# A change to a kernel

A Trainium2 kernel in Tile. Each change is traced through the code before it is run; then its result is given, and at the end why.

## The inputs

From the reference program:

~~~python
D_MODEL = 1024
BATCH = 1
SEQ = 256
DEPTH = 1
MEM_LEN = 256
CHUNK = 64
ML_HEADS = 4
ML_DV = D_MODEL // ML_HEADS
ML_DQK = ML_DV // 2
ML_QK_W = ML_HEADS * ML_DQK
ML_V_W = ML_HEADS * ML_DV
GDN_DK = 128
GDN_DV = 128
GDN_QK_HEADS = D_MODEL // GDN_DK
GDN_V_HEADS = 2 * GDN_QK_HEADS
GDN_QK_W = GDN_QK_HEADS * GDN_DK
GDN_V_W = GDN_V_HEADS * GDN_DV
GDN_CONV_CH = 2 * GDN_QK_W + GDN_V_W
CONV_K = 4
XA_HEADS = 4
XA_DH = D_MODEL // XA_HEADS
N_EXPERTS = 32
TOP_K = 4
D_EXPERT = D_MODEL
SWIGLU_LIMIT = 7.0
SWIGLU_ALPHA = 1.702
MOE_BLOCK = 256
DN_ALPHA = (2 * DEPTH) ** 0.25
DN_BETA = (8 * DEPTH) ** -0.25
LN_EPS = 1e-5
RMS_EPS = 1e-6
IN_SPLITS = (ML_QK_W, ML_QK_W, ML_V_W, ML_V_W, 2 * ML_HEADS,
             GDN_CONV_CH, GDN_V_W, GDN_V_HEADS, GDN_V_HEADS, D_MODEL, D_MODEL)
IN_W = sum(IN_SPLITS)
kernel_name = 'hybrid_mlstm_gdn_xattn_moe_deepnorm'
~~~

The reference program's inputs, by name, type and shape:

~~~text
x: float32 [1, 256, 1024]
mem: float32 [1, 256, 1024]
ln_in_g: float32 [1024]
ln_in_b: float32 [1024]
w_in: float32 [1, 1024, 11304]
ml_gate_bias: float32 [1, 8]
ml_norm_g: float32 [1, 1024]
gdn_conv_w: float32 [1, 4, 4096]
gdn_a_log: float32 [1, 16]
gdn_dt_bias: float32 [1, 16]
gdn_norm_g: float32 [1, 128]
w_branch_ml: float32 [1, 1024, 1024]
w_branch_gdn: float32 [1, 2048, 1024]
w_mix_out: float32 [1, 1024, 1024]
ln1_g: float32 [1, 1024]
ln1_b: float32 [1, 1024]
xa_wq: float32 [1, 1024, 1024]
xa_wk: float32 [1, 1024, 1024]
xa_wv: float32 [1, 1024, 1024]
xa_wo: float32 [1, 1024, 1024]
ln2_g: float32 [1, 1024]
ln2_b: float32 [1, 1024]
w_router: float32 [1, 1024, 32]
b_router: float32 [1, 32]
w_gu: float32 [1, 32, 1024, 2048]
b_gu: float32 [1, 32, 2048]
w_dn: float32 [1, 32, 1024, 1024]
b_dn: float32 [1, 32, 1024]
ln3_g: float32 [1, 1024]
ln3_b: float32 [1, 1024]
~~~

## The kernel

This version passes the check below. Parts that the changes do not touch are left out, as marked.

~~~python
from contextlib import ExitStack
import concourse.bass as bass
import concourse.tile as tile
from concourse import mybir
from concourse._compat import with_exitstack
F32 = mybir.dt.float32
F32R = mybir.dt.float32r
BF16 = mybir.dt.bfloat16
I32 = mybir.dt.int32
U32 = mybir.dt.uint32
AF = mybir.ActivationFunctionType
OP = mybir.AluOpType
AX = mybir.AxisListType
PSUM = bass.MemoryType.PSUM
DRAM = bass.MemoryType.DRAM
S = 256
D = 1024
KT = 8
CH = 64
NCH = S // CH
HQ = 8
HV = 16
MH = 4
NE = 32
# ... lines 25 to 31 stand in the diff
MQ0, MK0, MV0, MO0, MIF0 = 0, 512, 1024, 2048, 3072
CV0, GZ0, GA0, GM0, GG0 = 3080, 7176, 9224, 9256, 10280
class Block:
    def __init__(self, w2d, r0, c0, x, tm=False, first=True, last=True, evac=None, before=None, after=None):
        self.w2d, self.r0, self.c0, self.x, self.tm = w2d, r0, c0, x, tm
        self.first, self.last, self.evac, self.before, self.after = first, last, evac, before, after
        self.ps = None
@with_exitstack
def tile_layer(ctx: ExitStack, tc: tile.TileContext, A, out, stop=None):
    nc = tc.nc
    x2 = A["x"][0]
    mem2 = A["mem"][0]
    w_in = A["w_in"][0]
    ctx.enter_context(tc.manual_schedule())
    const = ctx.enter_context(tc.tile_pool(name="const", bufs=1))
    keep = ctx.enter_context(tc.tile_pool(name="keep", bufs=1))
    dram = ctx.enter_context(tc.tile_pool(name="dram", bufs=1, space=DRAM))
    pctx = ctx.enter_context(ExitStack())
    psum = pctx.enter_context(tc.tile_pool(name="psum", bufs=1, space=PSUM))
# ... lines 51 to 58 stand in the diff
    def ps_proj(name):
        return psum.tile([128, 512], F32, name=name, tag="pp", bufs=3)
    def ps_misc(name):
        return psum.tile([128, 512], F32, name=name, tag="pt", bufs=5)
    def a1(shape, dt, name):
        return act1.tile(shape, dt, name=name, tag="a1")
    def a2(shape, dt, name):
        return act2.tile(shape, dt, name=name, tag="a2")
    def t2(shape, name, dt=F32):
        return tmp.tile(shape, dt, name=name, tag="t2")
    def bcast_row(dst, ap1d):
        nc.gpsimd.dma_start(dst, bass.AP(tensor=ap1d.tensor, offset=ap1d.offset, ap=[[0, 128], [1, D]]))
    def dump(t):
        nc.sync.dma_start(out[0].rearrange("(t p) d -> p t d", p=128), t)
    blocks = []
    sides = []
    def load(b):
        b.raw = wpool.tile([128, KT, 256], F32, name="w_raw", tag="w_raw", bufs=2)
        for kh in range(2):
            r0 = b.r0 + kh * 512
            nc.sync.dma_start(b.raw[:, 4 * kh:4 * kh + 4],
                              b.w2d[r0:r0 + 512, b.c0:b.c0 + 256].rearrange("(k p) c -> p k c", p=128))
        b.hi, b.lo = [], []
    def split_part(b, c):
        if b.tm:
# ... lines 84 to 91 stand in the diff
        b.lo.append(lo)
    def half(b, c):
        xh, xl = b.x
        if b.ps is None:
            if b.last:
                b.ps = ps_proj("ps_proj").rearrange("p (c t) -> p c t", c=2)
            else:
                b.ps = [ps_proj("ps_proj0")[:, :256], ps_proj("ps_proj1")[:, :256]]
        cs = slice(c * 128, (c + 1) * 128)
        o = b.ps[c] if isinstance(b.ps, list) else b.ps[:, c]
        for k in range(KT):
            st, sp = b.first and k == 0, b.last and k == KT - 1
            if b.tm:
                wh, wl = b.hi[k // 4][:, k % 4], b.lo[k // 4][:, k % 4]
                nc.tensor.matmul(o, xh[:, k, cs], wh, start=st, stop=False, skip_group_check=True)
                nc.tensor.matmul(o, xh[:, k, cs], wl, start=False, stop=False, skip_group_check=True)
                nc.tensor.matmul(o, xl[:, k, cs], wh, start=False, stop=sp, skip_group_check=True)
            else:
                wh, wl = b.hi[c][:, k], b.lo[c][:, k]
                nc.tensor.matmul(o, wh, xh[:, k], start=st, stop=False, skip_group_check=True)
                nc.tensor.matmul(o, wh, xl[:, k], start=False, stop=False, skip_group_check=True)
                nc.tensor.matmul(o, wl, xh[:, k], start=False, stop=sp, skip_group_check=True)
# ... lines 114 to 119 left out
    def drain(g):
        if g in sides:
            for _ in g:
# ... lines 123 to 131 left out
    def run_blocks(seq, ahead=()):
# ... lines 133 to 136 left out
        for i, b in enumerate(seq):
            for c in range(2):
                if c == 0:
# ... lines 140 to 143 left out
                    while len(b.hi) < 2:
                        split_part(b, len(b.hi))
                nb = get(i + 1)
                if nb is not None and len(nb.hi) == c:
                    split_part(nb, c)
                if c == 0 and b.before:
                    b.before()
# ... lines 151 to 160 left out
    def evac_now(gen):
        for _ in gen:
            pass
    ident = const.tile([128, 128], F32, name="ident")
    imj = const.tile([128, 128], F32, name="imj")
    nc.gpsimd.iota(imj, pattern=[[1, 128]], base=0, channel_multiplier=-1, allow_small_or_imprecise_dtypes=True)
    nc.vector.tensor_scalar(ident, imj, 0.0, None, op0=OP.is_equal)
    ones = const.tile([128, 128], F32, name="ones")
    nc.vector.memset(ones, 1.0)
# ... lines 170 to 173 left out
    mt = a1([128, 2, D], F32, "mem_t")
    for t in range(2):
        nc.sync.dma_start(mt[:, t], mem2[t * 128:(t + 1) * 128])
    hres = keep.tile([128, 2, D], F32, name="hres")
    gb_in = a2([128, 2, D], F32, "ln_in_gb")
    bcast_row(gb_in[:, 0], A["ln_in_g"])
    bcast_row(gb_in[:, 1], A["ln_in_b"])
    def ln_norm(gb, mv, split_t=False):
        sd = sm.tile([128, 2], F32, name="ln_sd")
        nc.scalar.activation(sd, mv[:, :, 1], AF.Sqrt, bias=eps_ln)
        rs = sm.tile([128, 2], F32, name="ln_rs")
        nc.vector.reciprocal(rs, sd)
        for t in range(2):
            nc.vector.scalar_tensor_tensor(hres[:, t], hres[:, t], mv[:, t, 0:1], gb[:, 0], op0=OP.subtract, op1=OP.mult)
            nc.vector.scalar_tensor_tensor(hres[:, t], hres[:, t], rs[:, t:t + 1], gb[:, 1], op0=OP.mult, op1=OP.add)
            yield
    def transpose_split(src, hi, lo):
        for kp in range(KT // 2):
            ps = ps_misc("ps_tr").rearrange("p (k t) -> p k t", k=2)
            for k in range(2):
                for t in range(2):
                    nc.tensor.transpose(ps[:, k, t * 128:(t + 1) * 128],
                                        src[:, t, (2 * kp + k) * 128:(2 * kp + k + 1) * 128], ident)
            nc.scalar.copy(hi[:, 2 * kp:2 * kp + 2], ps)
            nc.vector.tensor_sub(lo[:, 2 * kp:2 * kp + 2], ps, hi[:, 2 * kp:2 * kp + 2])
            yield
    def small_params():
# ... lines 201 to 207 left out
        def col(dst, ap, off, n, step):
            nc.gpsimd.dma_start(dst, bass.AP(tensor=ap.tensor, offset=ap.offset + off, ap=[[step, n], [1, 1]]))
        col(rb[0:4, 0:1], A["ml_gate_bias"], 0, 4, 1)
        col(rb[64:68, 0:1], A["ml_gate_bias"], 4, 4, 1)
        for par in range(2):
            col(rb[96 + 8 * par:104 + 8 * par, 0:1], A["gdn_dt_bias"], par, 8, 2)
            col(rb[96 + 8 * par:104 + 8 * par, 1:2], A["gdn_a_log"], par, 8, 2)
        P["cw_r"] = t2([128, 128], "cw_r")
        nc.gpsimd.dma_start(P["cw_r"], A["gdn_conv_w"][0].rearrange("j (t c) -> (j t) c", c=128))
        P["ng_r"] = t2([9, 128], "ng_r")
        nc.gpsimd.dma_start(P["ng_r"][0:8], A["ml_norm_g"][0].rearrange("(t c) -> t c", c=128))
        nc.gpsimd.dma_start(P["ng_r"][8:9], A["gdn_norm_g"])
# ... lines 220 to 226 left out
    nc.vector.tensor_scalar(mask128, imj, 0.0, NEG, op0=OP.is_lt, op1=OP.mult)
    mask_t = mk_pool.tile([128, CH], F32, name="mask_t")
    mask_n = mk_pool.tile([128, CH], F32, name="mask_n")
    for par in range(2):
        q = slice(par * 64, par * 64 + 64)
        nc.vector.tensor_scalar(mask_t[q], imj[q, par * 64:par * 64 + 64], 0.0, NEG, op0=OP.is_lt, op1=OP.mult)
        nc.vector.tensor_scalar(mask_n[q], imj[q, par * 64:par * 64 + 64], 0.0, NEG, op0=OP.is_ge, op1=OP.mult)
    sel_m = mk_pool.tile([MH, MH, 128], F32, name="sel_m")
    nc.vector.tensor_copy(sel_m, ident[:MH, :MH][:, :, None].to_broadcast([MH, MH, 128]))
    sel_p = a2([16, HQ, 2, 64], F32, "sel_p")
    r16 = mk_pool.tile([16, 2, HQ], F32, name="r16")
    nc.vector.tensor_copy(r16, ident[:16, :16].rearrange("r (p h) -> r p h", p=2))
# ... lines 239 to 258 left out
    C = {}
    def gen_ln_in():
        st = sm.tile([128, 2, 2, 6], F32, name="ln_st0")
        mv = sm.tile([128, 2, 2], F32, name="ln_mv0")
        for t in range(2):
            for i in range(2):
                nc.vector.bn_stats(st[:, t, i], hres[:, t, i * 512:(i + 1) * 512])
# ... lines 266 to 268 left out
        yield from transpose_split(hres, hT_hi, hT_lo)
    def ev_xk(u):
        def f(ps):
            nc.scalar.copy(kT_sp[:, 2 * u:2 * u + 2], ps)
# ... lines 273 to 277 left out
    def gen_rows():
        fac = mk_pool.tile([128, 1], F32, name="fac")
        nc.scalar.activation(fac, P["rb"][:, 1:2], AF.Exp)
        nc.vector.tensor_scalar(fac, fac, -1.0, None, op0=OP.mult)
        rb = P["rb"]
        nc.scalar.copy(wsm_hi, wsm)
        nc.vector.tensor_sub(wsm_lo, wsm, wsm_hi)
        pv = ps_misc("ps_vec")
        nc.tensor.transpose(pv[:, 0:128], P["cw_r"], ident)
        nc.tensor.transpose(pv[:, 128:137], P["ng_r"], ident[:9, :9])
# ... lines 288 to 292 left out
        ps = ps_misc("ps_small")
# ... lines 294 to 365 left out
    def gen_decay():
# ... lines 367 to 371 left out
        for hp in range(4):
# ... lines 373 to 377 left out
            gc = gcol[:, :, 0, hs].rearrange("p c h -> p h c")
# ... lines 379 to 404 left out
    def ev_k(u, is_q):
        def f(ps):
# ... lines 407 to 430 left out
            for hh in range(2):
# ... lines 432 to 434 left out
                for c in range(NCH):
                    nc.scalar.activation(kdt[g][:, h0 + hh, c], pk[:, c], AF.Copy,
                                         scale=C["edec"][:, c, 2 * u + hh:2 * u + hh + 1])
# ... lines 438 to 460 left out
    def gen_inv():
# ... lines 462 to 469 left out
        am, xm, t1, xmt = inv1[:, 0], inv1[:, 1], inv2[:, 0], inv2[:, 1]
# ... lines 471 to 474 left out
        for _ in range(4):
# ... lines 476 to 499 left out
        for _ in range(IY):
            yield
        for hf in range(2):
# ... lines 503 to 512 left out
            for par in range(2):
                p0 = par * 64
                py = ps_misc("ps_y").rearrange("p (m i) -> p m i", i=32)
# ... lines 516 to 539 left out
    def gen_scan():
# ... lines 541 to 544 left out
        for c in range(NCH):
            V = {}
            def key_state(g):
# ... lines 548 to 553 left out
                t1 = t2([128, 4, 128], "sc_t")
# ... lines 555 to 632 left out
    M = {}
    def ev_mqk(u):
        def f(ps):
            if "qk" not in M:
                M["qk"] = a1([128, 2, MH, S], F32, "mqk")
            nc.scalar.activation(M["qk"][:, u // 2, 2 * (u % 2):2 * (u % 2) + 2], ps, AF.Copy,
                                 scale=1.0 if u < 2 else 128.0 ** -0.5)
# ... lines 640 to 650 left out
    def gen_mlstm():
# ... lines 652 to 655 left out
        def scores(hd):
            pa = ps_misc("ps_crow")
            nc.tensor.matmul(pa[:, :S], sel_m[:, hd], mc, start=True, stop=True)
            pb = ps_misc("ps_ms")
# ... lines 660 to 669 left out
        def values(hd):
# ... lines 671 to 683 left out
            for t in range(2):
                nc.scalar.activation(hm[:, t, hd * 256:(hd + 1) * 256], pn[:, t], AF.Copy, scale=v4[:, 0, hd, t:t + 1])
            jk = t2([128, 256], "ml_j")
            for t in range(2):
                nc.scalar.activation(jk, hm[:, t, hd * 256:(hd + 1) * 256], AF.Square, accum_out=v4[:, 1, hd, t:t + 1])
# ... lines 689 to 696 left out
        nc.scalar.activation(v4[:, 2], v4[:, 1], AF.Sqrt, bias=eps_rms, scale=1.0 / 256.0)
        nc.vector.reciprocal(v4[:, 2], v4[:, 2])
        for hd in range(MH):
            for t in range(2):
                hh = hm[:, t, hd * 256:(hd + 1) * 256]
                nc.vector.tensor_scalar(hh, hh, v4[:, 2, hd, t:t + 1], None, op0=OP.mult)
# ... lines 703 to 710 left out
    def ev_mo(u):
        def f(ps):
            drain(M["gen"])
            if "hT" not in M:
                M["hT"] = (a1([128, KT, S], F32R, "hmT_hi"), a1([128, KT, S], F32R, "hmT_lo"))
            hi, lo = M["hT"]
# ... lines 717 to 721 left out
            for k in range(2):
                for t in range(2):
                    nc.tensor.transpose(p[:, k, t * 128:(t + 1) * 128],
                                        hm[:, t, (2 * u + k) * 128:(2 * u + k + 1) * 128], ident)
            for k in range(2):
                nc.vector.scalar_tensor_tensor(sg[:, k], p[:, k], ng[:, 2 * u + k:2 * u + k + 1], sg[:, k],
                                               op0=OP.mult, op1=OP.mult)
            ks = slice(2 * u, 2 * u + 2)
            nc.scalar.copy(hi[:, ks], sg)
            nc.vector.tensor_sub(lo[:, ks], sg, hi[:, ks])
# ... lines 732 to 739 left out
    og = []
    def ev_gz(u):
        def f(ps):
            drain(C["scan"])
            if len(og) <= u // 4:
                og.append((a2([128, KT, S], F32R, f"og_hi{u // 4}"), a2([128, KT, S], F32R, f"og_lo{u // 4}")))
            sg = t2([128, 2, S], "gate_s")
            nc.scalar.activation(sg, ps, AF.Silu)
            hi, lo = og[u // 4]
            ks = slice(2 * (u % 4), 2 * (u % 4) + 2)
            nc.vector.tensor_mul(sg, sg, C["oT"][u // 4][:, ks])
            yield
            nc.scalar.copy(hi[:, ks], sg)
            nc.vector.tensor_sub(lo[:, ks], sg, hi[:, ks])
# ... lines 754 to 763 left out
    def ev_yg(u):
        def f(ps):
# ... lines 766 to 768 left out
            ks = slice(2 * u, 2 * u + 2)
# ... lines 770 to 772 left out
            nc.scalar.copy(mT[0][:, ks], sg)
# ... lines 774 to 778 left out
    def ev_res(which, u):
        def f(ps):
# ... lines 781 to 783 left out
            cs = slice(u * 256, (u + 1) * 256)
            nc.vector.scalar_tensor_tensor(hres[:, :, cs], hres[:, :, cs], ALPHA, ps, op0=OP.mult, op1=OP.add)
            for t in range(2):
                nc.vector.bn_stats(st[:, t, u], hres[:, t, cs])
# ... lines 788 to 794 left out
    wbm, wbg = A["w_branch_ml"][0], A["w_branch_gdn"][0]
    seq = [Block(A["xa_wk"][0], 0, u * 256, (memT_hi, memT_lo), evac=ev_xk(u)) for u in range(4)]
    conv = []
    for u, is_q in ((0, 1), (1, 1), (0, 0), (2, 1), (1, 0), (3, 1), (2, 0), (3, 0)):
        conv.append(Block(w_in, 0, CV0 + (0 if is_q else 1024) + u * 256, xh, evac=ev_k(u, bool(is_q))))
# ... lines 800 to 815 left out
    mix = [Block(A["w_mix_out"][0], 0, u * 256, None, tm=True, evac=ev_res(1, u)) for u in range(4)]
    load(seq[0])
    for t in range(2):
        nc.sync.dma_start(hres[:, t], x2[t * 128:(t + 1) * 128])
    for _ in transpose_split(mt, memT_hi, memT_lo):
# ... lines 821 to 827 left out
    conv[0].before = None
    def start_kk():
        def g():
            yield from gen_kk()
            yield from gen_inv()
            while C.get("v_done", 0) < HQ:
# ... lines 834 to 836 left out
    conv[10].before = start_kk
    def start_decay():
        spawn(gen_decay())
    conv[5].before = start_decay
# ... lines 841 to 849 left out
    for b in yml:
        b.x = M["hT"]
# ... lines 852 to 855 left out
    for u in range(4):
        br[3 * u + 1].x = og[0]
        br[3 * u + 2].x = og[1]
# ... lines 859 to 863 left out
    XA = {}
    def gen_mem2():
        mt2 = a1([128, 2, D], F32, "mem_t2")
        nc.gpsimd.dma_start(mt2, mem2.rearrange("(t p) d -> p t d", p=128))
        XA["m_hi"] = a1([128, KT, S], F32R, "memT2_hi")
        XA["m_lo"] = a1([128, KT, S], F32R, "memT2_lo")
        gb1 = XA["gb1"] = a1([128, 2, D], F32, "ln1_gb")
        bcast_row(gb1[:, 0], A["ln1_g"])
        bcast_row(gb1[:, 1], A["ln1_b"])
        for _ in range(3):
            yield
        yield from transpose_split(mt2, XA["m_hi"], XA["m_lo"])
    g_mem = spawn(gen_mem2())
    xv_b = [Block(A["xa_wv"][0], 0, u * 256, None, tm=True) for u in range(4)]
    xq_b = [Block(A["xa_wq"][0], 0, u * 256, None) for u in range(4)]
    wo_b = [Block(A["xa_wo"][0], 0, u * 256, None, tm=True, evac=ev_res(2, u)) for u in range(4)]
    run_blocks(mix, xv_b[:2])
    drain(g_mem)
    for g in list(sides):
        drain(g)
    for b in xv_b:
# ... lines 885 to 892 stand in the diff
    def load_expert_tile():
        n = W["n"]
        if n >= NE * 12:
# ... lines 896 to 905 stand in the diff
            k = i - 8
            nc.sync.dma_start(w.rearrange("p (k c) -> p k c", k=2),
                              A["w_dn"][0, e, k * 256:(k + 1) * 256, :].rearrange("(k p) c -> p k c", p=128))
        W["t"][e, i] = w
    wr = late.tile([128, KT, NE], F32, name="wr")
    nc.gpsimd.dma_start(wr, A["w_router"][0].rearrange("(k p) e -> p k e", p=128))
    br = late.tile([128, 1], F32, name="br")
    nc.gpsimd.memset(br, 0.0)
    nc.gpsimd.dma_start(br[0:NE], A["b_router"].rearrange("o e -> e o"))
    bgu = late.tile([128, 512], F32, name="bgu")
    for g in range(4):
        nc.gpsimd.dma_start(bgu[g * 32:(g + 1) * 32], A["b_gu"][0, :, g * 512:(g + 1) * 512])
    bdn = late.tile([64, 512], F32, name="bdn")
    for g in range(2):
        nc.gpsimd.dma_start(bdn[g * 32:(g + 1) * 32], A["b_dn"][0, :, g * 512:(g + 1) * 512])
    io32 = late.tile([128, NE], F32, name="io32")
    nc.gpsimd.iota(io32, pattern=[[1, NE]], base=0, channel_multiplier=0, allow_small_or_imprecise_dtypes=True)
    io64 = late.tile([128, CAP], F32, name="io64")
    nc.gpsimd.iota(io64, pattern=[[1, CAP]], base=0, channel_multiplier=0, allow_small_or_imprecise_dtypes=True)
    tri = late.tile([128, 128], BF16, name="tri")
    nc.vector.tensor_scalar(tri, imj, 0.0, None, op0=OP.is_gt)
    ones_b = late.tile([128, 128], BF16, name="ones_b")
    nc.vector.memset(ones_b, 1.0)
    g2r = late.tile([16, 128], F32, name="g2r")
    nc.gpsimd.dma_start(g2r[0:8], A["ln2_g"].rearrange("o (k p) -> (o k) p", p=128))
    nc.gpsimd.dma_start(g2r[8:16], A["ln2_b"].rearrange("o (k p) -> (o k) p", p=128))
    def gen_ln1():
        yield from ln_norm(XA["gb1"], LN[1][1])
        XA["h_hi"] = a1([128, KT, S], F32R, "h1T_hi")
        XA["h_lo"] = a1([128, KT, S], F32R, "h1T_lo")
# ... lines 936 to 944 stand in the diff
                XA["v"] = a1([128, 2, D], F32, "xv")
            nc.scalar.copy(XA["v"][:, :, u * 256:(u + 1) * 256], ps)
            return
            yield
        return f
    def attention(hd, q):
        kT = XA["kT"]
        if "o" not in XA:
            XA["o"] = (ax([128, KT, S], F32R, "xoT_hi"), ax([128, KT, S], F32R, "xoT_lo"))
        pss = ps_misc("ps_xs").rearrange("p (t m) -> p t m", t=2)
        pb = t2([128, 2, S], "x_p")
# ... lines 956 to 961 left out
        for t in range(2):
            nc.scalar.activation(pb[:, t], pss[:, t], AF.Exp, bias=v4[:, t, 0:1], accum_out=v4[:, t, 1:2])
        nc.vector.reciprocal(v4[:, :, 2], v4[:, :, 1])
        for t in range(2):
            nc.vector.tensor_scalar(pb[:, t], pb[:, t], v4[:, t, 2:3], None, op0=OP.mult)
        yield
        ppt = ps_misc("ps_xpt").rearrange("p (m t) -> p m t", m=2)
        for m in range(2):
            for t in range(2):
                nc.tensor.transpose(ppt[:, m, t * 128:(t + 1) * 128], pb[:, t, m * 128:(m + 1) * 128], ident)
        pT = t2([128, 2, S], "x_pT")
        nc.scalar.copy(pT, ppt)
        yield
        po = ps_misc("ps_xo").rearrange("p (d t) -> p d t", d=2)
        for d in range(2):
            for m in range(2):
                c0 = hd * 256 + d * 128
                nc.tensor.matmul(po[:, d], XA["v"][:, m, c0:c0 + 128], pT[:, m], start=m == 0, stop=m == 1)
        ks = slice(2 * hd, 2 * hd + 2)
        nc.scalar.copy(XA["o"][0][:, ks], po)
        nc.vector.tensor_sub(XA["o"][1][:, ks], po, XA["o"][0][:, ks])
    def ev_xq(u):
        def f(ps):
            q = t2([128, 2, S], "x_q")
            nc.scalar.activation(q, ps, AF.Copy, scale=1.0 / 16.0)
            yield
            yield from attention(u, q)
        return f
    for u in range(4):
        xv_b[u].evac = ev_xv(u)
        xq_b[u].evac = ev_xq(u)
# ... lines 993 to 1000 stand in the diff
    for g in list(sides):
        drain(g)
    for b in xq_b:
        b.x = (XA["h_hi"], XA["h_lo"])
    run_blocks(xq_b, xv_b[3:] + wo_b[:1])
    run_blocks(xv_b[3:], wo_b[:2])
    for g in list(sides):
        drain(g)
    for b in wo_b:
        b.x = XA["o"]
    while W["n"] < RING1:
        load_expert_tile()
# ... lines 1013 to 1053 stand in the diff
        nc.tensor.matmul(pl[g * 32:(g + 1) * 32, :S], wr[:, k], h2T[:, k], start=k < 4, stop=k >= 4)
    lgT = sm.tile([128, S], F32, name="lgT", bufs=1)
    nc.vector.tensor_scalar(lgT, pl[:, :S], br, None, op0=OP.add)
# ... lines 1057 to 1071 stand in the diff
        return psum.tile([128, 512], F32, name=name, tag="px", bufs=2)
    def ps_gu(name):
        return psum.tile([128, 512], F32, name=name, tag="pgu", bufs=2)
    pacc = [[psum.tile([128, 512], F32, name=f"pacc{t}{n}") for n in range(2)] for t in range(2)]
    lg = moe.tile([128, 2, NE], F32, name="lg")
    nc.vector.tensor_reduce(lg, pl2.rearrange("p t g e -> p t e g"), axis=AX.X, op=OP.add)
    top = moe.tile([128, 2, 8], F32, name="top")
    tix = moe.tile([128, 2, 8], U32, name="tix")
    for t in range(2):
        nc.vector.max(top[:, t], lg[:, t])
        nc.vector.max_index(tix[:, t], top[:, t], lg[:, t])
    tif = moe.tile([128, 2, 8], F32, name="tif")
    nc.vector.tensor_copy(tif, tix)
    oh4 = moe.tile([128, 2, 4, NE], F32, name="oh4")
    for t in range(2):
        nc.vector.tensor_tensor(oh4[:, t], io32[:, None, :].to_broadcast([128, 4, NE]),
                                tif[:, t, 0:4][:, :, None].to_broadcast([128, 4, NE]), op=OP.is_equal)
    rtd = moe.tile([128, 2, NE], F32, name="rtd")
    nc.vector.tensor_reduce(rtd, oh4.rearrange("p t k e -> p t e k"), axis=AX.X, op=OP.add)
    rtb = moe.tile([128, 2, NE], BF16, name="rtb")
    nc.vector.tensor_copy(rtb, rtd)
    pp = ps_x("ps_pos")[:, :3 * NE].rearrange("p (t e) -> p t e", t=3)
    nc.tensor.matmul(pp[:, 0], tri, rtb[:, 0], start=True, stop=True)
    nc.tensor.matmul(pp[:, 1], ones_b, rtb[:, 0], start=True, stop=False)
    nc.tensor.matmul(pp[:, 1], tri, rtb[:, 1], start=False, stop=True)
    nc.tensor.matmul(pp[:, 2], ones_b, rtb[:, 0], start=True, stop=False)
    nc.tensor.matmul(pp[:, 2], ones_b, rtb[:, 1], start=False, stop=True)
# ... lines 1099 to 1106 stand in the diff
        oh = mt2.tile([128, 2, EB, CAP], F32, name="oh", tag="oh", bufs=2)
        for t in range(2):
            nc.vector.tensor_tensor(oh[:, t], io64[:, None, :].to_broadcast([128, EB, CAP]),
                                    pos[:, t, b * EB:(b + 1) * EB][:, :, None].to_broadcast([128, EB, CAP]),
                                    op=OP.is_equal)
        xg = mt2.tile([128, KT, EB, CAP], F32, name="xg", tag="xg", bufs=2)
        for kp in range(2):
            ps = ps_x("ps_xg").rearrange("p (k e) -> p k e", k=4)
# ... lines 1115 to 1126 stand in the diff
    nc.scalar.activation(w4, w4, AF.Exp)
    nc.vector.tensor_reduce(wsum[:, :, 0], w4, axis=AX.X, op=OP.add)
    nc.vector.reciprocal(wsum[:, :, 1], wsum[:, :, 0])
    nc.vector.tensor_mul(w4, w4, wsum[:, :, 1:2].to_broadcast([128, 2, 4]))
    for t in range(2):
        nc.vector.tensor_mul(oh4[:, t], oh4[:, t], w4[:, t][:, :, None].to_broadcast([128, 4, NE]))
    gate = moe.tile([128, 2, NE], F32, name="gate")
    nc.vector.tensor_reduce(gate, oh4.rearrange("p t k e -> p t e k"), axis=AX.X, op=OP.add)
    ov = moe.tile([128, NE], F32, name="ov")
    nc.vector.tensor_scalar(ov, cnt, float(CAP), None, op0=OP.is_gt)
    zr32 = moe.tile([128, NE], F32, name="zr32")
    nc.vector.memset(zr32, 0.0)
    rank = moe.tile([128, NE], F32, name="rank")
    nc.vector.tensor_tensor_scan(rank, zr32, ov, 0.0, op0=OP.add, op1=OP.add)
    nov = moe.tile([1, 1], I32, name="nov")
# ... lines 1142 to 1152 stand in the diff
        nc.vector.tensor_copy(g2, gate[:, :, None, :].to_broadcast([128, 2, 2, NE]))
        for t in range(2):
            nc.tensor.transpose(pgt[:64, t * 128:(t + 1) * 128], g2[:, t].rearrange("p a e -> p (a e)"), ident)
# ... lines 1156 to 1166 stand in the diff
        sg = m2([128, 512], "sw_s")
        nc.scalar.activation(sg, g, AF.Sigmoid, scale=1.702)
        u = m2([128, 512], "sw_u")
        nc.vector.tensor_scalar(u, pu, 7.0, -7.0, op0=OP.min, op1=OP.max)
        nc.vector.scalar_tensor_tensor(g, u, 1.0, g, op0=OP.add, op1=OP.mult)
        nc.vector.tensor_mul(g, g, sg)
        return g
    def combine(e, ct, y):
# ... lines 1175 to 1189 stand in the diff
        pg = ps_gu("ps_g")
        pu = ps_gu("ps_u")
        for i, w in enumerate((pg, pu)):
            for n in range(2):
                g = 2 * i + n
                nc.tensor.matmul(w[n * 64:n * 64 + 64],
                                 ident[g * 32:(g + 1) * 32, g * 32 + e:g * 32 + e + 1].to_broadcast([NE, CAP]),
                                 bgu[g * 32:(g + 1) * 32], start=True, stop=False,
                                 tile_position=(g * 32, n * 64))
        for k in range(KT):
            for w, c0 in ((pg, 0), (pu, D)):
                for n in range(2):
                    nc.tensor.matmul(w[n * 64:n * 64 + 64], xg[:, k, ei], wt[e, k][:, c0 + n * 512:c0 + (n + 1) * 512],
                                     start=False, stop=k == KT - 1)
# ... lines 1204 to 1209 stand in the diff
        for b in range(4):
            nc.tensor.transpose(pa[:, b * 128:(b + 1) * 128], a[:, b * 128:(b + 1) * 128], ident)
        aT = m2([128, 4, 2, CAP], "aT")
        nc.scalar.copy(aT.rearrange("p b n s -> p (b n s)"), pa)
# ... lines 1214 to 1220 stand in the diff
            wd = wt[e, 8 + k // 2].rearrange("p (k c) -> p k c", k=2)[:, k % 2]
            for n in range(2):
                nc.tensor.matmul(py[n * 64:n * 64 + 64], aT[:, k % 4, k // 4], wd[:, n * 512:(n + 1) * 512],
                                 start=k == 0, stop=k == KT - 1)
        y = m2([128, 512], "y")
# ... lines 1226 to 1293 stand in the diff
    for t in range(2):
        for i in range(2):
            nc.vector.bn_stats(st3[:, t, i], acc[:, t, i * 512:(i + 1) * 512])
        nc.vector.bn_aggr(mv3[:, t], st3[:, t])
    nc.scalar.activation(sd3, mv3[:, :, 1], AF.Sqrt, bias=eps_ln)
    nc.vector.reciprocal(sd3, sd3)
    for t in range(2):
        nc.vector.scalar_tensor_tensor(acc[:, t], acc[:, t], mv3[:, t, 0:1], gb3[:, 0], op0=OP.subtract, op1=OP.mult)
        nc.vector.scalar_tensor_tensor(acc[:, t], acc[:, t], sd3[:, t:t + 1], gb3[:, 1], op0=OP.mult, op1=OP.add)
        nc.sync.dma_start(out[0, t * 128:(t + 1) * 128], acc[:, t])
_INS = ['x', 'mem', 'ln_in_g', 'ln_in_b', 'w_in', 'ml_gate_bias', 'ml_norm_g', 'gdn_conv_w', 'gdn_a_log',
        'gdn_dt_bias', 'gdn_norm_g', 'w_branch_ml', 'w_branch_gdn', 'w_mix_out', 'ln1_g', 'ln1_b',
        'xa_wq', 'xa_wk', 'xa_wv', 'xa_wo', 'ln2_g', 'ln2_b', 'w_router', 'b_router', 'w_gu', 'b_gu',
        'w_dn', 'b_dn', 'ln3_g', 'ln3_b']
def kernel(**inputs):
# ... lines 1309 to 1315 left out
    for name in _INS:
        a = _np.ascontiguousarray(inputs[name])
        arrays[f"in_{name}_dram"] = a
        aps[name] = nc.dram_tensor(f"in_{name}_dram", a.shape, _mybir.dt.from_np(a.dtype), kind="ExternalInput").ap()
    out = nc.dram_tensor("out_0_dram", (1, S, D), _mybir.dt.from_np(_np.dtype("float32")), kind="ExternalOutput").ap()
# ... lines 1321 to 1324 left out
~~~

## The check

Each version is built for the chip and then run in the instruction-level simulator with its race detector on. The run must end, and the outputs must be finite and agree with the reference within bounds. A version can fail by a data race, a semaphore race, a deadlock, NaN or inf, wrong values, a read of memory that it has not written, or a refusal by the build. The simulator fills memory that was never written with NaN and refuses most reads of bytes that still belong to an earlier tile. Tile gives a tile its slot at its first write; tiles of one tag take their slots in the order in which the code first writes them, while other ready work may be reordered; a deadlock over slots is found when the kernel is built.

## Change 1, to the kernel above

~~~diff
--- before.py
+++ after.py
@@ -25,7 +25,8 @@
 CAP = 64
 ALPHA = 2.0 ** 0.25
 NEG = -1.0e30
-RING1, RING2 = 6, 8
+RING1, RING2, RING3 = 6, 8, 6
+RING = RING1 + RING2 + RING3
 GM_AT = []
 IY = 6
 GM_PRE = 3
@@ -51,8 +52,9 @@
     sm = ctx.enter_context(tc.tile_pool(name="small", bufs=2))
     rctx = ctx.enter_context(ExitStack())
     wpool = rctx.enter_context(tc.tile_pool(name="wpool", bufs=1, side="right"))
-    act1 = rctx.enter_context(tc.tile_pool(name="act1", bufs=6, side="right"))
-    tmp = rctx.enter_context(tc.tile_pool(name="tmp", bufs=9, side="right"))
+    actx = ctx.enter_context(ExitStack())
+    act1 = actx.enter_context(tc.tile_pool(name="act1", bufs=6, side="right"))
+    tmp = actx.enter_context(tc.tile_pool(name="tmp", bufs=9, side="right"))
     lctx = ctx.enter_context(ExitStack())
     act2 = lctx.enter_context(tc.tile_pool(name="act2", bufs=9))
     mk_pool = lctx.enter_context(tc.tile_pool(name="mix_small", bufs=1))
@@ -84,8 +86,8 @@
             shape, raw = [128, 4, 256], b.raw[:, 4 * c:4 * c + 4]
         else:
             shape, raw = [128, KT, 128], b.raw[:, :, c * 128:(c + 1) * 128]
-        hi = wpool.tile(shape, F32R, name="w_hi", tag="w_hi", bufs=4)
-        lo = wpool.tile(shape, F32R, name="w_lo", tag="w_lo", bufs=4)
+        sp = wpool.tile([128, 2] + shape[1:], F32R, name="w_sp", tag="w_sp", bufs=4)
+        hi, lo = sp[:, 0], sp[:, 1]
         nc.scalar.copy(hi, raw)
         nc.vector.tensor_sub(lo, raw, hi)
         b.hi.append(hi)
@@ -885,8 +887,9 @@
         b.x = (XA["m_hi"], XA["m_lo"])
     lctx.close()
     late = ctx.enter_context(tc.tile_pool(name="late", bufs=1, reuse_waits="tile"))
-    xa2 = ctx.enter_context(tc.tile_pool(name="xa2", bufs=3, reuse_waits="tile"))
     ring1 = ctx.enter_context(tc.tile_pool(name="ring1", bufs=RING1, reuse_waits="tile"))
+    xctx = ctx.enter_context(ExitStack())
+    xa2 = xctx.enter_context(tc.tile_pool(name="xa2", bufs=3, reuse_waits="tile"))
     def ax(shape, dt, name):
         return xa2.tile(shape, dt, name=name, tag="ax")
     W = {"n": 0, "pool2": None, "t": {}}
@@ -896,10 +899,15 @@
             return
         W["n"] += 1
         e, i = divmod(n, 12)
-        if n % (RING1 + RING2) < RING1:
+        r = n % RING
+        if r < RING1:
             w = ring1.tile([128, 2 * D], F32, name="ew1", tag="ew1")
+        elif r < RING1 + RING2:
+            w = W["pool2"].tile([128, 2 * D], F32, name="ew2", tag="ew2")
+        elif r < RING1 + RING2 + 2:
+            w = wpool.tile([128, 2 * D], F32, name="ew3", tag="w_raw", bufs=2)
         else:
-            w = W["pool2"].tile([128, 2 * D], F32, name="ew2", tag="ew2")
+            w = wpool.tile([128, 2 * D], F32, name="ew4", tag="w_sp", bufs=4)
         if i < 8:
             nc.sync.dma_start(w, A["w_gu"][0, e, i * 128:(i + 1) * 128, :])
         else:
@@ -936,9 +944,6 @@
         yield from transpose_split(hres, XA["h_hi"], XA["h_lo"])
         kT = XA["kT"] = a1([128, KT, S], F32, "kT")
         nc.gpsimd.dma_start(kT.rearrange("p k t -> p (k t)"), kT_d)
-        gb2 = XA["gb2"] = ax([128, 2, D], F32, "ln2_gb")
-        bcast_row(gb2[:, 0], A["ln2_g"])
-        bcast_row(gb2[:, 1], A["ln2_b"])
     def ev_xv(u):
         def f(ps):
             if "v" not in XA:
@@ -993,8 +998,12 @@
     def fetch():
         if W["n"] < RING1:
             load_expert_tile()
-    for b in xv_b + xq_b + wo_b:
+    def fetch2():
+        while W["n"] < RING1 + RING2:
+            load_expert_tile()
+    for b in xv_b + xq_b:
         b.before = fetch
+    wo_b[1].before = fetch2
     g_ln1 = spawn(gen_ln1())
     run_blocks(xv_b[:3], xq_b[:2])
     drain(g_ln1)
@@ -1013,41 +1022,37 @@
     if stop == "h1":
         dump(hres)
         return
+    actx.close()
+    W["pool2"] = ring2 = ctx.enter_context(tc.tile_pool(name="ring2", bufs=RING2, side="right", reuse_waits="tile"))
     run_blocks(wo_b)
+    while W["n"] < RING:
+        load_expert_tile()
     pg2 = ps_misc("ps_g2")
     nc.tensor.transpose(pg2[:, :16], g2r, ident[:16, :16])
     g2c = late.tile([128, 16], F32, name="g2c")
     nc.vector.tensor_copy(g2c, pg2[:, :16])
-    h2 = hres
+    z = hres
     sd2 = sm.tile([128, 2], F32, name="ln2_sd")
     mv2 = LN[2][1]
     nc.scalar.activation(sd2, mv2[:, :, 1], AF.Sqrt, bias=eps_ln)
     nc.vector.reciprocal(sd2, sd2)
     for t in range(2):
-        nc.vector.tensor_scalar(h2[:, t], h2[:, t], mv2[:, t, 0:1], sd2[:, t:t + 1], op0=OP.subtract, op1=OP.mult)
-    gb2 = XA["gb2"]
-    def affine_rows():
-        for t in range(2):
-            nc.vector.tensor_mul(h2[:, t], h2[:, t], gb2[:, 0])
-            nc.vector.tensor_add(h2[:, t], h2[:, t], gb2[:, 1])
-    if stop == "h2":
-        affine_rows()
-        dump(h2)
-        return
+        nc.vector.tensor_scalar(z[:, t], z[:, t], mv2[:, t, 0:1], sd2[:, t:t + 1], op0=OP.subtract, op1=OP.mult)
+    def affine_col(dst, src, k, on_act):
+        g, b = g2c[:, k:k + 1], g2c[:, 8 + k:9 + k]
+        if on_act:
+            nc.scalar.activation(dst, src, AF.Identity, bias=b, scale=g)
+        else:
+            nc.vector.tensor_scalar(dst, src, g, b, op0=OP.mult, op1=OP.add)
     h2T = ax([128, KT, S], F32, "h2T")
     for kp in range(KT // 2):
         ps = ps_misc("ps_h2T").rearrange("p (k t) -> p k t", k=2)
         for t in range(2):
             for k in range(2):
                 nc.tensor.transpose(ps[:, k, t * 128:(t + 1) * 128],
-                                    h2[:, t, (2 * kp + k) * 128:(2 * kp + k + 1) * 128], ident)
+                                    z[:, t, (2 * kp + k) * 128:(2 * kp + k + 1) * 128], ident)
         for k in range(2):
-            kk = 2 * kp + k
-            if k:
-                nc.scalar.activation(h2T[:, kk], ps[:, k], AF.Identity, bias=g2c[:, 8 + kk:9 + kk], scale=g2c[:, kk:kk + 1])
-            else:
-                nc.vector.tensor_scalar(h2T[:, kk], ps[:, k], g2c[:, kk:kk + 1], g2c[:, 8 + kk:9 + kk],
-                                        op0=OP.mult, op1=OP.add)
+            affine_col(h2T[:, 2 * kp + k], ps[:, k], 2 * kp + k, bool(k))
     pl = ps_misc("ps_lg")
     for k in range(KT):
         g = k % 4
@@ -1057,15 +1062,11 @@
     pl2 = ps_misc("ps_lgT")[:, :S].rearrange("p (t g e) -> p t g e", t=2, g=4)
     for t in range(2):
         nc.tensor.transpose(pl2[:, t].rearrange("p g e -> p (g e)"), lgT[:, t * 128:(t + 1) * 128], ident)
-    rctx.close()
+    xctx.close()
     pctx.close()
-    moe = ctx.enter_context(tc.tile_pool(name="moe", bufs=1, side="right", reuse_waits="tile"))
-    mt2 = ctx.enter_context(tc.tile_pool(name="moe_tmp", bufs=8, side="right", reuse_waits="tile"))
-    ring2 = ctx.enter_context(tc.tile_pool(name="ring2", bufs=RING2, side="right", reuse_waits="tile"))
+    moe = ctx.enter_context(tc.tile_pool(name="moe", bufs=1, reuse_waits="tile"))
+    mt2 = ctx.enter_context(tc.tile_pool(name="moe_tmp", bufs=6, reuse_waits="tile"))
     psum = ctx.enter_context(tc.tile_pool(name="psum2", bufs=1, space=PSUM, reuse_waits="tile"))
-    W["pool2"] = ring2
-    while W["n"] < RING1 + RING2:
-        load_expert_tile()
     def m2(shape, name, dt=F32):
         return mt2.tile(shape, dt, name=name, tag="t2")
     def ps_x(name):
@@ -1099,8 +1100,6 @@
     pos = moe.tile([128, 2, NE], F32, name="pos")
     nc.vector.scalar_tensor_tensor(pos, pp[:, 0:2], 1.0, rtd, op0=OP.add, op1=OP.mult)
     nc.vector.tensor_scalar(pos, pos, -1.0, None, op0=OP.add)
-    cnt = moe.tile([128, NE], F32, name="cnt")
-    nc.vector.tensor_copy(cnt, pp[:, 2])
     EB = 2
     XG = {}
     def gather(b):
@@ -1115,12 +1114,14 @@
             for k in range(4):
                 kk = 4 * kp + k
                 for t in range(2):
-                    nc.tensor.matmul(ps[:, k], h2[:, t, kk * 128:(kk + 1) * 128],
+                    nc.tensor.matmul(ps[:, k], z[:, t, kk * 128:(kk + 1) * 128],
                                      oh[:, t].rearrange("p e s -> p (e s)"), start=t == 0, stop=t == 1)
-            (nc.scalar.copy if kp else nc.vector.tensor_copy)(xg[:, 4 * kp:4 * kp + 4].rearrange("p k e s -> p k (e s)"), ps)
+            for k in range(4):
+                affine_col(xg[:, 4 * kp + k].rearrange("p e s -> p (e s)"), ps[:, k], 4 * kp + k, bool(k % 2))
         XG[b] = (oh, xg)
-    affine_rows()
     gather(0)
+    cnt = moe.tile([128, NE], F32, name="cnt")
+    nc.vector.tensor_copy(cnt, pp[:, 2])
     w4 = moe.tile([128, 2, 4], F32, name="w4")
     wsum = moe.tile([128, 2, 2], F32, name="wsum")
     nc.vector.tensor_tensor(w4, top[:, :, 0:4], top[:, :, 0:1].to_broadcast([128, 2, 4]), op=OP.subtract)
@@ -1142,11 +1143,7 @@
     nc.vector.tensor_copy(nov, rank[0:1, NE - 1:NE])
     gov = moe.tile([128, 2, NE], F32, name="gov")
     nc.vector.scalar_tensor_tensor(gov, pos, float(CAP), gate, op0=OP.is_ge, op1=OP.mult)
-    acc = ax([128, 2, D], F32, "acc")
-    gb3 = ax([128, 2, D], F32, "ln3_gb")
-    bcast_row(gb3[:, 0], A["ln3_g"])
-    bcast_row(gb3[:, 1], A["ln3_b"])
-    def init_acc():
+    def expert_biases():
         pgt = ps_x("ps_gT")
         gT = m2([64, S], "gT")
         g2 = m2([128, 2, 2, NE], "g2")
@@ -1156,11 +1153,9 @@
         nc.vector.tensor_copy(gT, pgt[:64, :S])
         for t in range(2):
             for n in range(2):
-                ns = slice(n * 512, (n + 1) * 512)
                 q = slice(n * 32, n * 32 + 32)
-                pb = ps_x("ps_bdn")
-                nc.tensor.matmul(pb, gT[q, t * 128:(t + 1) * 128], bdn[q], start=True, stop=True)
-                nc.vector.scalar_tensor_tensor(acc[:, t, ns], h2[:, t, ns], ALPHA, pb, op0=OP.mult, op1=OP.add)
+                nc.tensor.matmul(pacc[t][n], gT[q, t * 128:(t + 1) * 128], bdn[q], start=True, stop=False,
+                                 skip_group_check=True)
     def swiglu(pg, pu):
         g = m2([128, 512], "sw_g")
         nc.vector.tensor_scalar(g, pg, 7.0, None, op0=OP.min)
@@ -1175,15 +1170,71 @@
         for t in range(2):
             for n in range(2):
                 q = slice(n * 64, n * 64 + 64)
-                nc.tensor.matmul(pacc[t][n], ct[q, t * 128:(t + 1) * 128], y[q], start=e == 0, stop=e == NE - 1,
+                nc.tensor.matmul(pacc[t][n], ct[q, t * 128:(t + 1) * 128], y[q], start=False, stop=e == NE - 1,
                                  skip_group_check=True)
+    def overflow(acc, ovt, brow, ovw):
+        hT, aT = ovt[:, 0], ovt[:, 1]
+        cur = moe.tile([128, 1], F32, name="cur")
+        nc.vector.memset(cur, 1.0)
+        sel = moe.tile([128, NE], F32, name="ov_sel")
+        gc = moe.tile([128, 4], F32, name="ov_gc")
+        scr = moe.tile([128, NE], F32, name="ov_scr")
+        eid = moe.tile([1, 1], I32, name="ov_eid")
+        n_ov = nc.values_load(nov[0:1, 0:1], min_val=0, max_val=NE)
+        with tc.For_i(0, n_ov, 1):
+            nc.vector.scalar_tensor_tensor(sel, rank, cur, ov, op0=OP.is_equal, op1=OP.mult)
+            nc.vector.tensor_scalar(cur, cur, 1.0, None, op0=OP.add)
+            for t in range(2):
+                nc.vector.scalar_tensor_tensor(scr, gov[:, t], 1.0, sel, op0=OP.mult, op1=OP.mult,
+                                               accum_out=gc[:, t:t + 1])
+            nc.vector.scalar_tensor_tensor(scr, io32, 1.0, sel, op0=OP.mult, op1=OP.mult, accum_out=gc[:, 2:3])
+            nc.vector.tensor_copy(eid, gc[0:1, 2:3])
+            ev = nc.sync.value_load(eid[0:1, 0:1], min_val=0, max_val=NE - 1)
+            nc.sync.dma_start(brow, A["b_gu"][0, bass.ds(ev, 1)])
+            nw = 0
+            for t in range(2):
+                for k in range(0, KT, 4):
+                    ps = ps_x("ov_hT")
+                    for i in range(4):
+                        nc.tensor.transpose(ps[:, i * 128:(i + 1) * 128], z[:, t, (k + i) * 128:(k + i + 1) * 128], ident)
+                    for i in range(4):
+                        affine_col(hT[:, k + i], ps[:, i * 128:(i + 1) * 128], k + i, bool(i % 2))
+                for j in range(2):
+                    pgu = [ps_gu("ov_g"), ps_gu("ov_u")]
+                    for i in range(2):
+                        c0 = i * D + j * 512
+                        nc.tensor.matmul(pgu[i], ones[0:1, :], brow[:, c0:c0 + 512], start=True, stop=False)
+                    for k in range(KT):
+                        w = ovw[nw % 2].rearrange("p (i c) -> p i c", i=2)[:, :, :512]
+                        nw += 1
+                        src = A["w_gu"][0, bass.ds(ev, 1), k * 128:(k + 1) * 128, :]
+                        src = src.rearrange("o p (i c) -> p (o i) c", i=2)[:, :, j * 512:(j + 1) * 512]
+                        nc.sync.dma_start(w, src)
+                        for i in range(2):
+                            nc.tensor.matmul(pgu[i], hT[:, k], w[:, i], start=False, stop=k == KT - 1)
+                    a = swiglu(pgu[0], pgu[1])
+                    pa = ps_x("ov_pa")
+                    for b in range(4):
+                        nc.tensor.transpose(pa[:, b * 128:(b + 1) * 128], a[:, b * 128:(b + 1) * 128], ident)
+                    nc.scalar.copy(aT[:, 4 * j:4 * j + 4].rearrange("p b s -> p (b s)"), pa)
+                py = [ps_gu("ov_y0"), ps_gu("ov_y1")]
+                for k in range(KT):
+                    w = ovw[nw % 2][:, :D]
+                    nw += 1
+                    nc.sync.dma_start(w, A["w_dn"][0, bass.ds(ev, 1), k * 128:(k + 1) * 128, :].rearrange("o p c -> (o p) c"))
+                    for n in range(2):
+                        nc.tensor.matmul(py[n], aT[:, k], w[:, n * 512:(n + 1) * 512], start=k == 0, stop=k == KT - 1)
+                for n in range(2):
+                    ns = slice(n * 512, (n + 1) * 512)
+                    nc.vector.scalar_tensor_tensor(acc[:, t, ns], py[n], gc[:, t:t + 1], acc[:, t, ns],
+                                                   op0=OP.mult, op1=OP.add)
     pend = None
     def expert(e):
         nonlocal pend
         oh, xg = XG[e // EB]
         ei = e % EB
         wt = W["t"]
-        og = m2([128, 2, 2, CAP], "ohg")
+        og = mt2.tile([128, 2, 2, CAP], F32, name="ohg", tag="t1", bufs=3)
         for t in range(2):
             nc.vector.tensor_scalar(og[:, t], oh[:, t, ei:ei + 1].to_broadcast([128, 2, CAP]),
                                     gate[:, t, e:e + 1], None, op0=OP.mult)
@@ -1204,6 +1255,8 @@
         a = swiglu(pg, pu)
         if pend:
             combine(*pend)
+        else:
+            expert_biases()
         if ei == EB - 1 and e + 1 < NE:
             gather(e // EB + 1)
         pa = ps_x("ps_aT")
@@ -1214,7 +1267,7 @@
         pc = ps_x("ps_ct")
         for t in range(2):
             nc.tensor.transpose(pc[:, t * 128:(t + 1) * 128], og[:, t].rearrange("p a s -> p (a s)"), ident)
-        ct = m2([128, S], "ct")
+        ct = mt2.tile([128, S], F32, name="ct", tag="t1", bufs=3)
         nc.vector.tensor_copy(ct, pc[:, :S])
         py = ps_x("ps_y")
         for k in range(KT):
@@ -1226,68 +1279,29 @@
         nc.scalar.copy(y, py)
         pend = (e, ct, y)
     for e in range(NE):
-        while W["n"] < min(NE * 12, 12 * (e + 1) + RING1 + RING2):
+        while W["n"] < min(NE * 12, 12 * (e + 1) + RING):
             load_expert_tile()
+        if e == NE - 1:
+            acc = ring1.tile([128, 2, D], F32, name="acc", tag="ew1")
+            gb2 = ring1.tile([128, 2, D], F32, name="ln2_gb", tag="ew1")
+            bcast_row(gb2[:, 0], A["ln2_g"])
+            bcast_row(gb2[:, 1], A["ln2_b"])
+            gb3 = ring2.tile([128, 2, D], F32, name="ln3_gb", tag="ew2")
+            bcast_row(gb3[:, 0], A["ln3_g"])
+            bcast_row(gb3[:, 1], A["ln3_b"])
+            for t in range(2):
+                nc.vector.scalar_tensor_tensor(acc[:, t], z[:, t], ALPHA, gb2[:, 0], op0=OP.mult, op1=OP.mult)
+                nc.vector.scalar_tensor_tensor(acc[:, t], gb2[:, 1], ALPHA, acc[:, t], op0=OP.mult, op1=OP.add)
+            ovt = ring2.tile([128, 2, KT, 128], F32, name="ov_t", tag="ew2")
+            brow = ring2.tile([128, 2 * D], F32, name="ov_b", tag="ew2")[0:1]
+            ovw = [ring2.tile([128, 2 * D], F32, name="ov_w", tag="ew2") for _ in range(2)]
+            overflow(acc, ovt, brow, ovw)
         expert(e)
-        if e == 0:
-            init_acc()
     combine(*pend)
     for t in range(2):
         for n in range(2):
             ns = slice(n * 512, (n + 1) * 512)
             nc.vector.tensor_add(acc[:, t, ns], acc[:, t, ns], pacc[t][n])
-    cur = moe.tile([128, 1], F32, name="cur")
-    nc.vector.memset(cur, 1.0)
-    n_ov = nc.values_load(nov[0:1, 0:1], min_val=0, max_val=NE)
-    with tc.For_i(0, n_ov, 1):
-        sel = moe.tile([128, NE], F32, name="ov_sel")
-        nc.vector.scalar_tensor_tensor(sel, rank, cur, ov, op0=OP.is_equal, op1=OP.mult)
-        nc.vector.tensor_scalar(cur, cur, 1.0, None, op0=OP.add)
-        gc = moe.tile([128, 4], F32, name="ov_gc")
-        scr = moe.tile([128, NE], F32, name="ov_scr")
-        for t in range(2):
-            nc.vector.scalar_tensor_tensor(scr, gov[:, t], 1.0, sel, op0=OP.mult, op1=OP.mult, accum_out=gc[:, t:t + 1])
-        nc.vector.scalar_tensor_tensor(scr, io32, 1.0, sel, op0=OP.mult, op1=OP.mult, accum_out=gc[:, 2:3])
-        eid = moe.tile([1, 1], I32, name="ov_eid")
-        nc.vector.tensor_copy(eid, gc[0:1, 2:3])
-        ev = nc.sync.value_load(eid[0:1, 0:1], min_val=0, max_val=NE - 1)
-        brow = ring1.tile([128, 2 * D], F32, name="ov_b", tag="ew1")[0:1]
-        nc.sync.dma_start(brow, A["b_gu"][0, bass.ds(ev, 1)])
-        aT = ring1.tile([128, 2, KT, 128], F32, name="ov_aT", tag="ew1")
-        aT = [aT[:, t] for t in range(2)]
-        for j in range(2):
-            pgu = [[ps_gu("ov_g"), ps_gu("ov_u")], [pacc[0][0], pacc[0][1]]]
-            for t in range(2):
-                for i in range(2):
-                    c0 = i * D + j * 512
-                    nc.tensor.matmul(pgu[t][i], ones[0:1, :], brow[:, c0:c0 + 512], start=True, stop=False)
-            for k in range(KT):
-                w = ring2.tile([128, 2, D], F32, name="ov_w", tag="ew2")[:, :, :512]
-                src = A["w_gu"][0, bass.ds(ev, 1), k * 128:(k + 1) * 128, :]
-                src = src.rearrange("o p (i c) -> p (o i) c", i=2)[:, :, j * 512:(j + 1) * 512]
-                nc.sync.dma_start(w, src)
-                for t in range(2):
-                    for i in range(2):
-                        nc.tensor.matmul(pgu[t][i], h2T[:, k, t * 128:(t + 1) * 128], w[:, i],
-                                         start=False, stop=k == KT - 1)
-            for t in range(2):
-                a = swiglu(pgu[t][0], pgu[t][1])
-                pa = ps_x("ov_pa")
-                for b in range(4):
-                    nc.tensor.transpose(pa[:, b * 128:(b + 1) * 128], a[:, b * 128:(b + 1) * 128], ident)
-                nc.scalar.copy(aT[t][:, 4 * j:4 * j + 4].rearrange("p b s -> p (b s)"), pa)
-        py = [[pacc[1][0], pacc[1][1]], [ps_gu("ov_y0"), ps_gu("ov_y1")]]
-        for k in range(KT):
-            w = ring2.tile([128, 2 * D], F32, name="ov_wd", tag="ew2")[:, :D]
-            nc.sync.dma_start(w, A["w_dn"][0, bass.ds(ev, 1), k * 128:(k + 1) * 128, :].rearrange("o p c -> (o p) c"))
-            for t in range(2):
-                for n in range(2):
-                    nc.tensor.matmul(py[t][n], aT[t][:, k], w[:, n * 512:(n + 1) * 512], start=k == 0, stop=k == KT - 1)
-        for t in range(2):
-            for n in range(2):
-                ns = slice(n * 512, (n + 1) * 512)
-                nc.vector.scalar_tensor_tensor(acc[:, t, ns], py[t][n], gc[:, t:t + 1], acc[:, t, ns],
-                                               op0=OP.mult, op1=OP.add)
     st3 = moe.tile([128, 2, 2, 6], F32, name="ln_st3")
     mv3 = moe.tile([128, 2, 2], F32, name="ln_mv3")
     sd3 = moe.tile([128, 2], F32, name="ln_sd3")
~~~

### Trace

1. Inventory, in diff order.
 - Constants: RING3=6, RING=20.
 - Pools: `act1` and `tmp` move to `actx`; `wpool` stays in `rctx`.
 - `split_part`: one `w_sp` tile (4 slots) replaces `w_hi` and `w_lo`.
 - Left side: `ring1` goes below `xa2`, which moves to `xctx`.
 - `load_expert_tile`: r=n%20 picks ew1, ew2, w_raw or w_sp.
 - `ln2_gb` leaves `ax`. `fetch2` is added on `wo_b[1]`. `actx.close()` and ring2 now come before `run_blocks(wo_b)`.
 - `h2` becomes unscaled `z`, and `affine_col` applies gain and bias after transposes or gathers.
 - `xctx.close()` replaces `rctx.close()`. `moe` and `moe_tmp` (6) go left.
 - `cnt` is read after `gather(0)`. Biases go into `pacc`, and combine always has start=False.
 - `overflow` runs before expert 31 with pre-made ring tiles. og and ct use tag t1 (3).

2. Do `sp` shapes match? For tm, [128,2,4,256] is 8192 bytes; otherwise [128,2,8,128] is 8192 bytes. `sp[:, 0]` keeps [128,4,256] or [128,8,128], so `b.hi[c][:, k]` still indexes properly. ACT writes hi, DVE writes lo from raw and hi. Two splits per block, for this block and the next, make four. Shapes and slot count agree.

3. Is the pool order legal? Right: wpool, act1, tmp; `actx.close()` takes the top two, then ring2 sits above wpool. Left: late, ring1, xa2; `xctx.close()` takes xa2, then moe and moe_tmp. Both sides are closed from the top.

4. Who uses act1 or tmp after `actx.close()`? Attention and its sides are drained before it. wo_b reads `XA["o"]` from xa2. The printed part of `ev_res` reads hres, ps and st only; lines 781 to 783 are left out. Ring2 has `reuse_waits="tile"`, and its waits are on attention work already issued. `fetch2` finds `pool2` set. The `ax` tiles are xoT_hi, xoT_lo and h2T: three for three slots, and h2T has no reader after the logits.

5. Expert ring, first trip. `while W["n"] < RING` runs after `run_blocks(wo_b)`, so n=14,15 take w_raw and 16..19 take w_sp once their matmuls are done. At e=0 the target is 32: n=20..31 reuse the slots of n=0..11, expert 0's own tiles, already loaded. The DMAs wait on expert 0's matmuls, which do not need n≥20. Middle, e=15: target 212, so n=200..211 replace 180..191, expert 15. Last loads, e=30: n=380..383 have r=0..3 and replace 360..363, expert 30. No cycle.

6. Slots at e=31. Ring1 holds 364, 365 (expert 30) and 380..383. acc and gb2 take the two old ones. Ring2 holds 366..371 (expert 30) and 372, 373 (expert 31). gb3, ovt, brow and two ovw need five of six. Each is 8192 bytes. No expert 31 tile is displaced.

7. Does a tag rotate strictly? The question matters twice: `pp` stays live over two `ps_xg` allocations in two px slots, and y of expert 30 stays live over the overflow loop's 2*2*3=12 t2 tiles in six slots. The a1 tag answers it: after mem_t, memT_hi, memT_lo, hT_hi, hT_lo, kT_sp come the kdup tiles, one for each of the eight `ev_k`. With six slots, strict rotation would place the fourth kdup on hT_hi, which later blocks such as gz still read. The passing kernel could not build that way, so a free slot is taken. Thus `ps_xg` twice uses px's other slot, and the loop's three-tile groups use the five t2 slots beside y.

8. Slots in t1 and t2. Tag t1: ct(e-1), og(e), ct(e) make three; combine frees ct(e-1) before ct(e) is written. Expert 0 adds gT and g2 in t2, when sw_s and sw_u are finished. Six suffice.

9. PSUM. px 2, pgu 2, pacc 4 make eight banks. In expert 0 `pend` is None, so `expert_biases` writes each pacc with start=True over 128 partitions by 512 columns before combine(0), which comes in expert 1. The Trainium skill page on PSUM says start clears the bank's bits and later matmuls accumulate. Overflow no longer writes pacc, so sums stay intact through the loop. `stop` falls at e=31. Each group is alone in its bank.

10. `affine_col`: DVE and ACT read one PSUM bank alternately and write SBUF. The PSUM page makes concurrent reads a collision, but Tile serialises same-bank access of two engines. g2c is filled from g2r rows 0..15 before use; gain is column k, bias 8+k. Empty gather slots now hold beta rather than 0; ct is zero there and the expert output finite, so they contribute zero.

11. Values. acc = ALPHA*z*g + ALPHA*b equals ALPHA*h2. b_dn enters pacc weighted by gate for all tokens, as before. For t=0 and 1, overflow fills hT chunks 0..7, then j=0 fills aT 0..3 and j=1 fills 4..7, and py scaled by gc adds to acc. brow is loaded per trip; ones[0:1] gives K=1. `nw` alternates the two ovw, 24 loads per t, and Tile orders each reload after its matmuls.

12. Loop carry. `cur` is set before the loop; sel, gc, scr, eid, ovt, brow and ovw are rewritten each trip before reads. With zero trips none is read. Inside the body no other ew1 or ew2 tile is allocated. The default back edge drains and bars all engines, so trip two cannot overlap trip one. Expert 31's weights were issued earlier and are read after the loop under Tile's waits.

13. Space in the MoE phase, bytes: wpool 49152, ring2 65536, ring1 49152, late 6596, moe_tmp 12288+3072+2048+8192=25600, moe about 3588: 199624. The Trainium skill's SBUF page gives about 208 KiB, leaving about 13,200 for const, keep and small; hres and three 128-square tiles take 9728. The other const, keep and small tiles are not all printed, so the total cannot be formed. The attention phase reaches 197060 plus the same unseen part; the growth over it is 2564. The mixer phase is 190464 plus `mk_pool`, which holds several KiB.

14. Weighing. No printed line yields a race, stale read, cycle or wrong number. The riskiest new access is y of expert 30 held across the overflow loop, closed by free-slot allocation in step 7. The remaining doubt is the SBUF total of step 13 and tiles created before but first written inside the loop. A pass is forecast.

Verdict before the run: it passes the check (chance of passing: 77 in 100).

### Result

The version deadlocked.

~~~text
DeadlockException: Deadlock detected!
Tile sw_g_10613 (needed by I-10539, BassTileLoopBlock from kernel.py::1184) is waiting for a slot of tag 't2' of pool 'moe_tmp' (bufs=6); only 1 of that tag's slots is held (by y_10502), but this control-flow block can't start until as many are free as its body uses.
If the tiles on a line above must be live at the same time, raise bufs= for their tag or give some of them another tag.
  line 1335, in kernel: with _tile.TileContext(nc) as tc:
~~~

## Trying a fix

The loop block cannot get its slots for `sw_g_10613`: of the six `t2` slots of `moe_tmp` one is held by `y_10502`, and the block starts only when as many are free as its body uses. The body calls `swiglu` four times, twice per `t`, so it makes 12 `t2` tiles and likely claims all six slots. The `y` is expert 30's, held in `pend`; its reader, `combine(*pend)`, sits in `expert(31)`, after the loop. Moving `overflow` before `expert(e)` at `e == NE - 1` set this off; the old loop followed the last combine. The repair must end that `y` before the block. More buffers might only let the body claim more, so combining first is surer. `expert(31)` then meets an empty `pend`, and the `else` must not restart `pacc`.

~~~diff
--- before.py
+++ after.py
@@ -1256,5 +1256,5 @@
         if pend:
             combine(*pend)
-        else:
+        elif e == 0:
             expert_biases()
         if ei == EB - 1 and e + 1 < NE:
@@ -1296,4 +1296,6 @@
             brow = ring2.tile([128, 2 * D], F32, name="ov_b", tag="ew2")[0:1]
             ovw = [ring2.tile([128, 2 * D], F32, name="ov_w", tag="ew2") for _ in range(2)]
+            combine(*pend)
+            pend = None
             overflow(acc, ovt, brow, ovw)
         expert(e)
~~~

Expert 30's last readers of `y` and `ct` now precede the loop, so all six `t2` slots can become free. Biases still start each `pacc` once, at expert 0, and every combine runs once, in order; expert 31 is still combined after the loop. No tile or byte is added. The ring tiles first written inside the block need four `ew2` slots beside `gb3`, with six available. A hidden fault in those tiles' lifetimes or in unprinted space remains possible, but a pass is likelier. Chance of passing: 76 in 100.

The patched version passed the check.

The pass confirms that, with `y` released before the block, the loop finds its slots and the values stay right; the patched version was not run on a chip. The patch cures the fault, giving up only expert 30's combine behind expert 31's first matmuls. The message bears out the guess that the body "likely claims all six slots": with one of the six held, the other five were too few for the block to start. "The repair must end that `y` before the block" is too strong: the message also offers another tag. The `elif` hunk was not tested alone.

## Why change 1 failed

The deciding rule comes from the message: a control-flow block waits at its start for all the slots of a tag that its body uses, so a tile whose reader stands behind the block can hold it for ever. Before the change the loop stood after the last `combine(*pend)`, with no `y` pending, and that order protected it. The number that the body counts is not printed, but it follows: one of six slots was held and the five others were not enough, so it is all six.

On a chip. The build stops while the instructions are being ordered, so no program exists and nothing reaches a chip.

The trace in hindsight. Step 7 went wrong. It saw that "y of expert 30 stays live over the overflow loop's 2*2*3=12 t2 tiles in six slots", then closed this with "the loop's three-tile groups use the five t2 slots beside y". That took the slots of a `For_i` to be had as in straight-line code, one tile at a time from whatever is free. The evidence was the `a1` tag, whose cited tiles are made outside any loop and say nothing of a block's entry condition.

Step 12 checked that the body allocates no other `ew1` or `ew2` tile, but not what `t2` needed at entry. Step 8 ended with "Six suffice" after looking at expert 0; at the entry of the overflow loop, with `y` held, six did not. Step 14 named the right access but leaned on step 7, so its claim that no printed line yields a cycle was false as well.

The printed code gave all parts except the block's entry rule, which only the message states. The removed loop followed `combine(*pend)`, so the move across that line was visible. The cited counts, twelve tiles and five slots, recount correctly.

To carry over. When a change moves a runtime loop across the reader of a pending tile, check each tag that the loop body allocates for a tile held from before the loop and released only after it. The message's rule asks for as many free slots at the block's start as the body uses, so fitting the tiles one group at a time is not enough.
